# A change to a kernel

A Trainium2 kernel in raw Bass. Each change is traced through the code before it is run; then its result is given, and at the end why.

## The inputs

From the reference program:

~~~python
D_MODEL = 1024
BATCH = 1
SEQ = 1024
DEPTH = 1
D_MIX = D_MODEL
POOL_WINDOWS = (2, 4, 8, 16)
POOL_GROUPS = len(POOL_WINDOWS)
POOL_CH = 64
POOL_WIDTH = POOL_GROUPS * POOL_CH
MAX_WIN = max(POOL_WINDOWS)
HGRN_WIDTH = D_MIX - POOL_WIDTH
HGRN_HEAD_DIM = 128
HGRN_HEADS = HGRN_WIDTH // HGRN_HEAD_DIM
CHUNK = 64
D_FF = 4 * D_MODEL
RMS_EPS = 1e-5
IN_WIDTH = POOL_WIDTH + 4 * HGRN_WIDTH
GRID_W = 64
NA_HEADS = 8
NA_HEAD_DIM = 64
D_ATTN = NA_HEADS * NA_HEAD_DIM
NA_KH = 8
NA_KW = 16
Q_BLOCK_W = 16
K_BLOCK_W = 2 * NA_KW
N_COL_BLOCKS = GRID_W // Q_BLOCK_W
CONV_CH = 512
CONV_K = 31
D_FF_2 = 2816
FFN_CONV_K = 3
D_IN = 3 * D_ATTN + 2 * CONV_CH + 2 * D_MODEL
EPS = 1e-6
NEG = -1e30
_drawn_inputs = setup_inputs
def setup_inputs(seed=0):
    out = dict(first_inputs(seed))
    for name, value in second_inputs(seed + 1).items():
        if name != "x":
            out[name + "_2"] = value
    return out
def setup_inputs(seed=0):
    import zlib
    import numpy as np
    out = dict(_drawn_inputs(seed))
    spreads = {}
    factors = {'b_in_2': 7.935,
     'rpb_2': 7.892,
     'conv_dw_b_2': 8.0,
     'conv_ln_b_2': 21.567,
     'ffn_dw_b_2': 7.827,
     'conv_ln_g_2': 2.672}
    for name, (base, spread) in spreads.items():
        noise = np.random.default_rng([zlib.crc32(name.encode()), seed]).standard_normal(out[name].shape)
        drawn = base * np.exp(spread * noise) if base else spread * noise
        out[name] = __import__('jax').numpy.asarray(drawn.astype(out[name].dtype))
    for name, factor in factors.items():
        out[name] = (out[name] * factor).astype(out[name].dtype)
    return out
~~~

## The kernel

This version passes the check below. Parts that the changes do not touch are left out, as marked.

~~~python
import concourse.bass as bass
from concourse import mybir
from contextlib import ExitStack
F32 = mybir.dt.float32
F32R = mybir.dt.float32r
U32 = mybir.dt.uint32
ACT = mybir.ActivationFunctionType
ALU = mybir.AluOpType
AX = mybir.AxisListType
P = 128
SEQ = 1024
D = 1024
KT = D // P
# ... lines 14 to 35 left out
GROUPS = GRID_W // GROUP_W
UNITS = 2 * GROUPS
# ... lines 38 to 44 left out
CT = CONV_CH // P
# ... lines 46 to 80 left out
T_CB = T_MLP + 4 * MLP_CHUNKS
T_PAIRS = T_CB + CT
T_MERGE = T_PAIRS + 4 * PAIRS
T_OUT2 = T_MERGE + 3 * KT
T_FFN = T_OUT2 + KT
# ... lines 86 to 97 left out
KB = 1024
A_X = BASE
A_HI = A_X + 32 * KB
A_LO = A_HI + 32 * KB
# ... lines 102 to 104 left out
A_CONST = A_WLO + 8 * KB
A_ARENA = A_CONST + 9 * KB
A_END = 229344
def two_blocks(nc, dram, out):
    ctx = ExitStack()
    with ctx:
# ... lines 111 to 116 left out
        h_hi = at("h_hi", [P, KT, SEQ], A_HI, F32R)
        h_lo = at("h_lo", [P, KT, SEQ], A_LO, F32R)
# ... lines 119 to 132 left out
        rinv = at("rinv", [P, SEQ], A_CONST + 5 * KB)
# ... lines 134 to 180 left out
        (sig_cb, q_hi, q_lo, k_hi, k_lo, v_t, v_keys, bias_raw, prob_t, bias, near_mask, prob, u_t, qk32,
         conv_pool) = arena(
            ("sig_cb", [P, CT, SEQ], F32), ("q_hi", [P, SEQ], F32R), ("q_lo", [P, SEQ], F32R),
            ("k_hi", [P, SEQ], F32R), ("k_lo", [P, SEQ], F32R), ("v_t", [P, SEQ], F32),
# ... lines 185 to 188 left out
        conv_hi, att_hi, mix2, sig_a, sig_b = arena(
            ("conv_hi", [P, CT, SEQ], F32R), ("att_hi", [P, PAIRS, SEQ], F32R), ("mix2", [P, KT, SEQ], F32),
# ... lines 191 to 197 left out
        psum = ctx.enter_context(nc.psum_tensor("psum", [P, BANKS, HALF], F32))
        def banks(b, n=2):
            return psum[:, b:b + n, :].rearrange("p b t -> p (b t)")
# ... lines 201 to 208 left out
        def by_row(tile):
            return tile.rearrange("p (r g c) -> p r g c", g=GROUPS, c=GROUP_W)
        def by_group(tile):
            return tile.rearrange("p (g r c) -> p r g c", g=GROUPS, c=GROUP_W)
# ... lines 213 to 215 left out
        tile_done = sem("tile_done")
# ... lines 217 to 248 left out
        mix_split = sem("mix_split")
# ... lines 250 to 301 left out
        v_read = sem("v_read")
# ... lines 303 to 340 left out
        gate_b_read = sem("gate_b_read")
# ... lines 342 to 345 left out
        merged = sem("merged")
# ... lines 347 to 455 left out
        def _(pool):
# ... lines 457 to 462 left out
            def split(n, slot, _):
                pool.wait_ge(weight_loaded[slot], arrived(n, slot))
                if not isinstance(n, int) or n >= 2:
                    pool.wait_ge(tile_done, n - 1)
# ... lines 467 to 480 left out
            def between(n, i, j):
                if n == T_PAIRS + 2:
# ... lines 483 to 490 left out
        def _(pe):
            def product(n, slot, first_bank, hi, lo, part=range(KT), split=None, halves=range(2)):
                pe.wait_ge(weight_split, n + 1)
                for k in part:
                    if split is not None:
                        pe.wait_ge(*split(k))
                    wh = w_hi[:, slot, k * P:(k + 1) * P]
                    wl = w_lo[:, slot, k * P:(k + 1) * P]
                    for j, (w, a) in enumerate(((wh, hi), (wh, lo), (wl, hi))):
                        for t in halves:
                            last = pe.matmul(psum[:, first_bank + t, :], w, a[:, k, t * HALF:(t + 1) * HALF],
                                             start=(k == 0 and j == 0), stop=(k == KT - 1 and j == 2))
                if part[-1] == KT - 1 and halves[-1] == 1:
                    last.then_inc(tile_done, 1)
            def down(n, slot, first_group, hi, lo, after_group=lambda g: None):
                pe.wait_ge(weight_split, n + 1)
                for g in range(8):
# ... lines 508 to 515 left out
                    last.then_inc(down_done if g < 7 else tile_done, 1)
# ... lines 517 to 537 left out
            def pool_product(j, half):
                product(T_POOL + j, j, 2 * j, h_hi, h_lo, split=normed(H_MIX1 + KT * half), halves=[half])
# ... lines 540 to 556 left out
            def project_f(h):
                pe.wait_ge(zv_ready, h)
                product(h * 4 + T_HEADS, 0, 0, h_hi, h_lo)
            def project_q(h, part=range(KT)):
                pe.wait_ge(*((pool_u_ready, 2) if isinstance(h, int) and h == 0 else (zg_ready, h)))
                product(h * 4 + (T_HEADS + 1), 1, 2, h_hi, h_lo, part)
            def project_i(h, part=range(KT)):
                pe.wait_ge(zf_ready, h + 1)
                product(h * 4 + (T_HEADS + 2), 0, 0, h_hi, h_lo, part)
            def project_g(h):
                pe.wait_ge(zq_ready, h + 1)
                product(h * 4 + (T_HEADS + 3), 1, 2, h_hi, h_lo)
# ... lines 569 to 639 left out
            product(T_HEADS, 0, 6, h_hi, h_lo)
# ... lines 641 to 657 left out
            def out_tile(n, slot, part):
                product(n, slot, 2 * slot, h_hi, h_lo, part, split=lambda k: (mix_split, k + 1))
# ... lines 660 to 667 left out
            def project_out(count, first_tile, first_added):
                with pe.Fori(0, count) as i:
                    for s in range(2):
                        pe.wait_ge(x_added, i * 2 + (first_added + s + 1))
                        product(i * 2 + (first_tile + s), s, 2 * s, h_hi, h_lo)
            project_out(KT // 2 - 1, T_OUT1 + 2, 2)
            def up_product(n, slot, tile, read, first_bank):
                pe.wait_ge(read, tile + 1)
                product(n, slot, first_bank, h_hi, h_lo)
# ... lines 677 to 683 left out
            product(T_MLP, 0, 0, h_hi, h_lo, split=normed(H_MLP))
            sum_features(sq_sum, SUMS_MLP + KT - 1, 4)
            product(T_MLP + 1, 1, 2, h_hi, h_lo)
            with pe.Fori(0, MLP_CHUNKS - 2) as i:
                mlp_up_part(i + 1, i * 4 + (T_MLP + 2))
                mlp_down_part(i, i * 4 + (T_MLP + 4))
            mlp_up_part(MLP_CHUNKS - 1, T_CB - 6)
            mlp_down_part(MLP_CHUNKS - 2, T_CB - 4)
            mlp_down_part(MLP_CHUNKS - 1, T_CB - 2, mlp_hi_last, mlp_lo_last)
            product(T_CB, 0, 0, h_hi, h_lo, split=normed(H_MIX2))
            product(T_CB + 1, 1, 2, h_hi, h_lo, range(KT // 2))
            sum_features(sq_sum, SUMS_MIX2 + KT + 3, 4)
            product(T_CB + 1, 1, 2, h_hi, h_lo, range(KT // 2, KT))
            sum_features(sq_sum_gain, SUMS_MIX2 + 2 * KT - 1, 6)
            pe.wait_ge(mean_log, 3)
            product(T_CB + 2, 0, 4, h_hi, h_lo)
            pe.wait_ge(block_mean, 1)
            product(T_CB + 3, 1, 6, h_hi, h_lo)
            def scores(p, s):
                g, head_rows = s // 2, slice(DH * (s % 2), DH * (s % 2 + 1))
                first, n = key_groups(g)
                pe.wait_ge(scores_max, p * UNITS + (s + 1))
                for j, (q, k) in enumerate(((q_hi, k_hi), (q_hi, k_lo), (q_lo, k_hi))):
                    last = pe.matmul(psum[:, 4 + s % 2, 0:n * P], q[head_rows, g * P:(g + 1) * P],
                                     k[head_rows, first * P:(first + n) * P], start=(j == 0), stop=(j == 2))
                last.then_inc(scores_done, 1)
            def turn_probabilities(p, s):
                pe.wait_ge(prob_ready, p * UNITS + (s + 1))
                pe.wait_ge(prob_t_ready, p * UNITS + (s + 1))
                _, n = key_groups(s // 2)
                turn(prob, 6 + s % 2, [prob[:, s % 3, c * P:(c + 1) * P] for c in range(n)], prob_turned)
            def weigh_values(p, s):
                first, n = key_groups(s // 2)
                pe.wait_ge(prob_t_ready, p * UNITS + (s + 3))
                pe.wait_ge(att_ready, p * 4 + (s // 4 + 3))
                for c in range(n):
                    last = pe.matmul(psum[:, (s // 4) % 2, (s % 4) * P:(s % 4 + 1) * P], v_keys[:, first + c, :],
                                     prob_t[:, s % 2, c * P:(c + 1) * P], start=(c == 0), stop=(c == n - 1))
                last.then_inc(prob_t_used, 1)
            pe.wait_ge(cb_read, 2)
            product(T_PAIRS, 0, 2, h_hi, h_lo)
            with pe.Fori(0, PAIRS) as p:
                pe.wait_ge(att_ready, p * 4 + 4)
                product(p * 4 + (T_PAIRS + 1), 1, 0, h_hi, h_lo)
# ... lines 728 to 745 stand in the diff
                    if s >= 4:
                        weigh_values(p, s - 4)
                    if s >= UNITS:
                        k = 2 * (s - UNITS)
                        product(p * 4 + (T_PAIRS + 4), 0, 2, h_hi, h_lo, range(k, k + 2))
            def gate_a(d, n, slot, part=range(KT)):
                pe.wait_ge(gate_a_read, d)
                product(n, slot, 2, h_hi, h_lo, part)
            def gate_b(d, n, slot, part=range(KT)):
                if not isinstance(d, int) or d >= 1:
                    pe.wait_ge(gate_b_read, d)
                product(n, slot, 0, h_hi, h_lo, part)
            def both_branches(d, n, slot):
                pe.wait_ge(weight_split, n + 1)
                for branch, split, read, bank, hi, lo in ((0, PAIRS, branch_a, 4, att_hi, att_lo),
                                                          (1, PAIRS + CT, branch_b, 6, conv_hi, conv_lo)):
                    pe.wait_ge(branch_split, split)
                    pe.wait_ge(read, d + 1)
                    for k in range(4):
                        at_k = slice((4 * branch + k) * P, (4 * branch + k + 1) * P)
                        wh, wl = w_hi[:, slot, at_k], w_lo[:, slot, at_k]
                        for j, (w, a) in enumerate(((wh, hi), (wh, lo), (wl, hi))):
                            for t in range(2):
                                last = pe.matmul(psum[:, bank + t, :], w, a[:, k, t * HALF:(t + 1) * HALF],
                                                 start=(k == 0 and j == 0), stop=(k == 3 and j == 2))
                last.then_inc(tile_done, 1)
            def merge_step(d, n, slot):
                gate_a(d + 1, n, slot)
                gate_b(d + 1, n + 1, 1 - slot)
                both_branches(d, n + 2, slot)
            pe.wait_ge(att_ready, 4 + 4 * PAIRS)
            def sum_channels(src, added, first_bank, done):
                pe.wait_ge(ln_added, added)
                for t in range(2):
                    last = pe.matmul(psum[:, first_bank + t, :], ones[:, :], src[:, t * HALF:(t + 1) * HALF],
                                     start=True, stop=True)
                last.then_inc(done, 1)
            gate_b(0, T_MERGE + 1, 1)
            sum_channels(ln_inv, CT - 1, 4, ln_summed)
            gate_a(1, T_MERGE + 2, 0)
            sum_channels(ln_sq[:, 0, :], 2 * (CT - 1), 6, ln_var)
            gate_b(1, T_MERGE + 3, 1)
            both_branches(0, T_MERGE + 4, 0)
            merge_step(1, T_MERGE + 5, 1)
            with pe.Fori(1, KT // 2 - 1) as i:
                for s in range(2):
# ... lines 792 to 797 stand in the diff
            def ffn_up_part(c, n):
                for j in range(4):
                    up_product(n + j, j % 2, c * 4 + j, ffn_read, 2 * (j % 2))
            def ffn_down_part(c, n, after_group=lambda j, g: None, hi=ffn_hi, lo=ffn_lo):
                pe.wait_ge(act_split, c * 2 + (2 * MLP_CHUNKS + 4))
                for j in range(2):
                    down(n + j, j, c * 16 + (16 * MLP_CHUNKS + 8 * j), hi, lo,
                         lambda g: after_group(j, g))
            product(T_FFN, 0, 0, h_hi, h_lo, split=normed(H_FFN))
            sum_features(sq_sum, SUMS_FFN + KT - 1, 4)
            product(T_FFN + 1, 1, 2, h_hi, h_lo)
            for j in range(2, 4):
                up_product(T_FFN + j, j % 2, j, ffn_read, 2 * (j % 2))
            with pe.Fori(0, FFN_CHUNKS - 2) as i:
                ffn_up_part(i + 1, i * 6 + (T_FFN + 4))
                ffn_down_part(i, i * 6 + (T_FFN + 8))
            ffn_up_part(FFN_CHUNKS - 1, T_END - 8)
            ffn_down_part(FFN_CHUNKS - 2, T_END - 4)
            def turn_back(d):
                pe.wait_ge(down_added, 4 + 16 * (MLP_CHUNKS + FFN_CHUNKS - 1) + 2 * (d + 1))
                if d >= 2:
                    pe.wait_ge(y_copied, d - 1)
                turn(x_t, 2 * (d % 2), [x_t[:, d, t * P:(t + 1) * P] for t in range(KT)], y_turned)
            def after_group(j, g):
                group = 8 * j + g
                if group >= 4 and group % 2 == 0:
                    turn_back(group // 2 - 2)
            ffn_down_part(FFN_CHUNKS - 1, T_END - 2, after_group, ffn_hi_last, ffn_lo_last)
            turn_back(KT - 2)
            turn_back(KT - 1)
            pe.wait_ge(sq_summed, SUMS_OUT + KT - 1)
            for t in range(KT):
                last = pe.matmul(psum[:, 4, t:t + 1], sq_sum[:, t * P:(t + 1) * P], ones[:, 0:1], start=True, stop=True)
            last.then_inc(norm_summed, 1)
        @block.scalar
        def _(act):
            def square(d, first_sum, part=slice(0, SEQ)):
                if d > SQ_SLOTS:
                    act.wait_ge(sq_summed, first_sum + d - SQ_SLOTS)
                dst = sq[:, d % SQ_SLOTS, part] if d else sq_sum[:, part]
                act.activation(dst, x_t[:, d, part], ACT.Square).then_inc(sq_ready, 1)
            def inverse(m, norm, eps):
                act.wait_ge(norm_summed, norm)
                act.activation(rinv[:, :], banks(4), ACT.Ln, scale=1.0 / D, bias=eps[:, :]).then_inc(mean_log, 1)
                act.wait_ge(mean_log, m + 1)
                act.activation(rinv[:, :], rinv[:, :], ACT.Exp, scale=-0.5).then_inc(rinv_ready, 1)
            def hi_part(d, gain, part=slice(0, SEQ)):
                act.activation(h_hi[:, d, part], x_t[:, d, part], ACT.Copy, scale=gain).then_inc(h_hi_ready, 1)
# ... lines 846 to 892 left out
            for j in range(2):
                act.wait_ge(pool_mixed, j + 1)
                act.activation(mix1[:, j, :], banks(4 + 2 * j), ACT.Copy,
                               scale=col("pool_scale", j)).then_inc(pool_ready, 1)
            def mix_hi(d, mix, ready):
                act.wait_ge(*ready)
                act.activation(h_hi[:, d, :], mix[:, d, :], ACT.Copy).then_inc(mix_hi_ready, 1)
            def mix1_hi(d):
                mix_hi(d, mix1, (pool_ready, d + 1) if d < 2 else (y_ready, d))
            def head(h, last):
# ... lines 903 to 929 left out
                if last:
                    act.wait_ge(tile_done, T_OUT1)
# ... lines 932 to 936 left out
                act.activation(v_tok[:, :, :].rearrange("p c v -> p (c v)"), banks(6), ACT.Copy).then_inc(v_ready, 1)
# ... lines 938 to 945 left out
                act.activation(kd_tok[:, :, :].rearrange("p c k -> p (c k)"), banks(6), ACT.Copy)\
                   .then_inc(kd_tok_ready, 1)
                act.wait_ge(o_done, h + 1)
                act.activation(e_t[:, 1, :], banks(6), ACT.Square).then_inc(o_sq, 1)
                act.wait_ge(o_mean, h + 1)
                act.activation(e_t[:, 0, :], banks(4), ACT.Ln, scale=1.0 / P, bias=eps1[:, :]).then_inc(o_log, 1)
# ... lines 952 to 959 left out
            for n in SPLIT_BY_ACT:
                act.wait_ge(weight_loaded[n % 2], arrived(n, n % 2))
                act.wait_ge(tile_done, n - 1)
                act.activation(w_hi[:, n % 2, :], w_raw[:, n % 2, :], ACT.Copy).then_inc(weight_hi, 1)
            def split_activations(a, hi, first, after):
                if after is not None:
                    act.wait_ge(tile_done, after)
# ... lines 967 to 973 left out
            def next_norm(m, norm, first_added, first_sum, last_use, gain, eps):
# ... lines 975 to 977 left out
                act.wait_ge(tile_done, last_use)
# ... lines 979 to 1002 left out
            act.wait_ge(tile_done, T_CB - 2)
# ... lines 1004 to 1013 left out
            act.activation(rinv1[:, :], banks(4), ACT.Ln, scale=1.0 / D, bias=eps1[:, :]).then_inc(mean_log, 1)
            act.wait_ge(mean_log, 3)
            act.activation(rinv[:, :], rinv1[:, :], ACT.Exp, scale=-1.0)
            act.activation(rinv1[:, :], rinv1[:, :], ACT.Exp, scale=-0.5).then_inc(block_rinv1, 1)
            act.wait_ge(block_mean, 1)
            act.activation(rinv[:, :], rinv[:, :], ACT.Ln, scale=1.0 / D, bias=eps2[:, :]).then_inc(mean_log, 1)
            act.wait_ge(mean_log, 4)
            act.activation(rinv[:, :], rinv[:, :], ACT.Exp, scale=-0.5).then_inc(rinv_ready, 1)
# ... lines 1022 to 1032 left out
            with act.Fori(0, PAIRS) as p:
                act.wait_ge(scores_max, p * UNITS + 2)
# ... lines 1035 to 1059 left out
                for s in range(UNITS + 5):
                    if s < UNITS:
                        act.wait_ge(neg_max_ready, p * UNITS + (s + 1))
# ... lines 1063 to 1065 left out
                    if s == 1:
                        act.wait_ge(v_tiles_turned, p + 1)
                        act.activation(v_keys[:, :, :].rearrange("p g v -> p (g v)"), banks(2), ACT.Copy)\
                           .then_inc(v_tiles_ready, 1)
                    if 2 <= s < UNITS + 2:
                        u = s - 2
                        act.wait_ge(prob_turned, p * UNITS + (u + 1))
                        act.wait_ge(prob_t_used, p * UNITS + (u + 1))
# ... lines 1074 to 1077 left out
                    if s >= 5 and (s - 5) % 4 == 3:
                        b = (s - 5) // 4
                        act.wait_ge(x_spilled, 16 * (1 + SPILLS))
                        act.wait_ge(prob_t_used, p * UNITS + (2 + 4 * b + 4))
                        for j in range(2):
                            half = slice(DH * j, DH * (j + 1))
                            dst = att_t[half, bass.ds(p, 1), :].rearrange("p a (r g c) -> p g (a r) c", g=GROUPS, c=GROUP_W)
                            src = psum[half, b % 2, :].rearrange("p (g j r c) -> p g j r c", g=2, j=2, c=GROUP_W)
                            last = act.activation(dst[:, 2 * b:2 * b + 2, :, :], src[:, :, j, :, :], ACT.Identity,
                                                  bias=v_bias[half, bass.ds(p, 1)])
                        last.then_inc(att_ready, 1)
            act.wait_ge(att_ready, 4 + 4 * PAIRS)
            act.wait_ge(scores_done, UNITS * PAIRS)
            def gate_a(d, slot):
                act.wait_ge(gate_a_read, d + 1)
                act.activation(sig_a[:, slot, :], sig_a[:, slot, :], ACT.Sigmoid, bias=col("b_in_2", d + GA2 // P))\
                   .then_inc(gate_a_ready, 1)
            def gate_b(d):
                act.wait_ge(gate_b_read, d + 1)
                act.activation(sig_b[:, :], sig_b[:, :], ACT.Sigmoid, bias=col("b_in_2", d + GB2 // P))\
                   .then_inc(gate_b_ready, 1)
            for c in range(PAIRS):
                act.activation(att_hi[:, c, :], att_t[:, c, :], ACT.Copy).then_inc(branch_hi, 1)
            act.wait_ge(ln_summed, 1)
            act.activation(ln_mean[:, :], banks(4), ACT.Copy, scale=1.0 / CONV_CH).then_inc(ln_mean_ready, 1)
            for c in range(CT):
                act.wait_ge(ln_centred, c + 1)
                act.activation(ln_sq[:, c, :], conv_t[:, c, :], ACT.Square).then_inc(ln_sq_ready, 1)
            gate_a(0, 0)
            gate_b(0)
            act.wait_ge(ln_var, 1)
            act.activation(ln_inv[:, :], banks(6), ACT.Ln, scale=1.0 / CONV_CH, bias=eps2[:, :]).then_inc(ln_log, 1)
            act.wait_ge(ln_log, 1)
            act.activation(ln_inv[:, :], ln_inv[:, :], ACT.Exp, scale=-0.5).then_inc(ln_inv_ready, 1)
            for c in range(CT):
                act.wait_ge(ln_scaled, c + 1)
                act.activation(conv_t[:, c, :], conv_t[:, c, :], ACT.Silu, scale=col("conv_ln_g_2", c),
                               bias=col("conv_ln_b_2", c)).then_inc(ln_silu, 1)
                act.wait_ge(ln_silu, c + 1)
                act.activation(conv_hi[:, c, :], conv_t[:, c, :], ACT.Copy).then_inc(branch_hi, 1)
            with act.Fori(0, KT // 2 - 1) as i:
                for s in range(2):
# ... lines 1120 to 1129 stand in the diff
            def ffn_middle(c):
                for j in range(2):
                    for part, buf in enumerate((ffn_gate, ffn_val)):
                        act.wait_ge(ffn_read, c * 4 + (2 + 2 * j + part + 1))
                        act.wait_ge(act_ready, c * 2 + (2 * MLP_CHUNKS + j))
                        k = c * 2 + (part * FT2 + j)
                        act.activation(buf[:, :], ffn_z[:, part, :], ACT.Identity, scale=col("ffn_dw_w_2/1", k),
                                       bias=col("ffn_dw_b_2", k)).then_inc(ffn_mid, 1)
                    act.wait_ge(ffn_right, c * 4 + (2 * j + 1))
                    act.activation(ffn_gate[:, :], ffn_gate[:, :], ACT.Gelu).then_inc(ffn_gelu, 1)
            next_norm(4, 5, 2 + KT, SUMS_FFN, T_FFN, "norm2_g_2", eps2)
            ffn_middle(0)
            split_activations(ffn_a, ffn_hi, 2 * MLP_CHUNKS, None)
            with act.Fori(0, FFN_CHUNKS - 2) as i:
                ffn_middle(i + 1)
                split_activations(ffn_a, ffn_hi, i * 2 + (2 * MLP_CHUNKS + 2), i * 6 + (T_FFN + 10))
            ffn_middle(FFN_CHUNKS - 1)
            split_activations(ffn_a, ffn_hi_last, 2 * (MLP_CHUNKS + FFN_CHUNKS) - 2, None)
            act.wait_ge(tile_done, T_END - 2)
            act.dma_start(out_gain[:, :], bass.AP(dram["norm_f_g_2"].tensor, 0, [[0, P], [1, D]]))\
               .then_inc(out_gain_loaded, 16)
            def take_back(d):
                act.wait_ge(y_turned, d + 1)
                act.activation(y_tok[:, :, d * P:(d + 1) * P], banks(2 * (d % 2)).rearrange("p (t f) -> p t f", f=P),
                               ACT.Copy).then_inc(y_copied, 1)
            for d in range(KT):
                act.wait_ge(down_added, 4 + 16 * (MLP_CHUNKS + FFN_CHUNKS - 1) + 2 * (d + 1))
                square(d, SUMS_OUT)
                if d >= 2:
                    take_back(d - 2)
            take_back(KT - 2)
            take_back(KT - 1)
            act.wait_ge(norm_summed, 6)
            act.activation(out_inv[:, :], psum[:, 4, 0:KT], ACT.Ln, scale=1.0 / D, bias=eps2[:, :]).then_inc(mean_log, 1)
            act.wait_ge(mean_log, 6)
            act.activation(out_inv[:, :], out_inv[:, :], ACT.Exp, scale=-0.5).then_inc(out_inv_ready, 1)
        @block.vector
        def _(dve):
            dve.sem_inc(down_added, 4)
            dve.sem_inc(x_added, 2)
# ... lines 1170 to 1178 left out
            for free in (branch_a, branch_b, merged):
# ... lines 1180 to 1186 left out
            def lo_part(d, gain, first, part=slice(0, SEQ)):
                dve.wait_ge(h_hi_ready, first + d + 1)
                dve.scalar_tensor_tensor(h_lo[:, d, part], x_t[:, d, part], gain, h_hi[:, d, part].bitcast(F32),
# ... lines 1190 to 1214 left out
            def take(z, n, bank, ready):
                dve.wait_ge(tile_done, n + 1)
                dve.tensor_tensor(z[:, :], banks(bank), rinv[:, :], ALU.mult).then_inc(ready, 1)
# ... lines 1218 to 1227 left out
            for j in range(2):
                dve.wait_ge(tile_done, T_POOL + j + 1)
                dve.tensor_tensor(pool_u[:, j, POOL_PAD:], banks(2 * j), rinv[:, :], ALU.mult).then_inc(pool_u_ready, 1)
# ... lines 1231 to 1270 left out
            def mix_lo(m, d, mix):
                dve.wait_ge(mix_hi_ready, KT * m + d + 1)
                dve.tensor_tensor(h_lo[:, d, :], mix[:, d, :], h_hi[:, d, :].bitcast(F32),
                                  ALU.subtract).then_inc(mix_split, 1)
            def head(h, last):
# ... lines 1276 to 1287 left out
                def merge_diagonal():
# ... lines 1289 to 1291 left out
                    dve.copy_predicated(s_t[:, :].rearrange("p (c t) -> p c t", t=CHUNK), mask,
                                        banks(6).rearrange("p (c t) -> p c t", t=CHUNK)).then_inc(level_merged, 1)
                def merge(l, bank):
                    n, s = CHUNK >> (l + 1), 1 << l
                    dve.wait_ge(level_merged, h * (LEVELS + 1) + (l + 1))
                    dve.wait_ge(level_done, h * (LEVELS + 1) + (l + 2))
                    dve.sem_inc(dve_passed, 1)
                    keys = CHUNK if l < LEVELS - 1 else CHUNK // 2
                    mask = pair_mask[0:keys, l * CHUNK // 2:(l + 1) * CHUNK // 2].bitcast(U32)\
                        .rearrange("p (n s) -> p n s", s=s).unsqueeze(1).to_broadcast([keys, NC, n, s])
                    right = s_t[0:keys, :].rearrange("p (c n two s) -> p c n two s", c=NC, two=2, s=s)[:, :, :, 1, :]
                    dve.copy_predicated(right, mask, psum[0:keys, bank, :].rearrange("p (c n s) -> p c n s", c=NC, s=s))\
                       .then_inc(level_merged, 1)
                def begin_mix(*tiles):
                    if last:
                        for d in tiles:
                            mix_lo(0, d, mix1)
# ... lines 1309 to 1317 left out
                merge(0, 4)
# ... lines 1319 to 1321 left out
                merge(1, 5)
# ... lines 1323 to 1330 left out
                merge(2, 4)
                move(4)
                merge(3, 5)
                move(5)
                merge(4, 6)
                move(6)
                merge(5, 4)
                if not last:
                    take_q(h + 1)
                merge(6, 5)
# ... lines 1341 to 1356 left out
                dve.tensor_tensor(e_t[:, 1, :], banks(6), e_t[:, 0, :], ALU.mult).then_inc(o_scaled, 1)
# ... lines 1358 to 1366 left out
            mix_lo(0, KT - 1, mix1)
            def add_out(first_tile, first_sum, first_ready, gain, first_h):
                for d in range(KT):
                    dve.wait_ge(tile_done, first_tile + d + 1)
                    if d == KT - 1:
                        dve.wait_ge(x_back_last, 16)
                    dve.tensor_tensor(x_t[:, d, :], x_t[:, d, :], banks(2 * (d % 2)), ALU.add).then_inc(x_added, 1)
# ... lines 1374 to 1381 left out
            def add_down(c, n, first_chunk, after_group=lambda g: None):
                for part in range(2):
                    for g in range(8):
                        if g < 7:
                            dve.wait_ge(down_done, c * 14 + (14 * first_chunk + 7 * part + g + 1))
                        else:
                            dve.wait_ge(tile_done, n + (part + 1))
# ... lines 1389 to 1396 left out
            def mlp_relu(c, n):
                for j in range(2):
                    dve.wait_ge(tile_done, n + (j + 1))
                    dve.wait_ge(act_split, c * 2 + (j + 1))
                    dve.scalar_tensor_tensor(mlp_a[:, j, :], banks(2 * j), 0.0, rinv[:, :], ALU.max, ALU.mult)\
# ... lines 1402 to 1443 left out
            dve.tensor_tensor(rinv[:, :], rinv[:, :], banks(6), ALU.mult).then_inc(block_mean, 1)
            dve.wait_ge(rinv_ready, 3)
            dve.tensor_tensor(rinv[:, :], rinv[:, :], rinv1[:, :], ALU.mult).then_inc(rinv_ready, 1)
            dve.wait_ge(rinv_ready, 4)
            for c in range(CT):
                dve.wait_ge(tile_done, T_CB + c + 1)
                dve.tensor_tensor(sig_cb[:, c, :], banks(2 * c), rinv[:, :], ALU.mult).then_inc(cb_read, 1)
# ... lines 1451 to 1458 left out
            with dve.Fori(0, PAIRS) as p:
                def convolve(taps):
                    acc = conv_t[:, bass.ds(p, 1), :].rearrange("p a t -> p (a t)")
                    for tap in taps:
                        w = col("conv_dw_w_2", p * CONV_K + tap)
                        if tap == 0:
                            dve.tensor_scalar(acc, u_t[:, 0:SEQ], w, col("conv_dw_b_2", p), ALU.mult, ALU.add)\
                               .then_inc(conv_step, 1)
                        else:
                            dve.wait_ge(conv_step, p * CONV_STEPS + tap)
                            dve.scalar_tensor_tensor(acc, u_t[:, tap:tap + SEQ], w, acc, ALU.mult, ALU.add)\
                               .then_inc(conv_step, 1)
                u = u_t[:, CONV_PAD:CONV_PAD + SEQ]
                dve.wait_ge(tile_done, p * 4 + (T_PAIRS + 1))
                dve.tensor_tensor(u, banks(2), rinv[:, :], ALU.mult).then_inc(u_read, 1)
                dve.wait_ge(u_read, p + 1)
                dve.wait_ge(cb_ready, CT)
                dve.scalar_tensor_tensor(u, u, col("b_in_2", p + CA2 // P),
                                         sig_cb[:, bass.ds(p, 1), :].rearrange("p a t -> p (a t)"),
                                         ALU.add, ALU.mult).then_inc(u_ready, 1)
                dve.wait_ge(u_ready, p + 1)
                dve.wait_ge(x_spilled, 16 * (1 + SPILLS))
                convolve(range(0, 5))
                dve.wait_ge(tile_done, p * 4 + (T_PAIRS + 2))
                dve.tensor_tensor(by_group(qk32[:, :]), by_row(banks(0)), by_row(rinv[:, :]), ALU.mult)\
                   .then_inc(q_read, 1)
                dve.wait_ge(mask_loaded, 16)
                dve.wait_ge(bias_loaded, p * 16 + 16)
                dve.tensor_tensor(bias[:, :, 0:5:2, :], bias_raw[:, :, :, :],
                                  near_mask[:, 0:1, :].unsqueeze(1).to_broadcast([P, 2, 3, P]), ALU.add)
                dve.tensor_tensor(bias[:, :, 1:4:2, :], bias_raw[:, :, 0:3:2, :],
                                  near_mask[:, 1:3, :].unsqueeze(1).to_broadcast([P, 2, 2, P]),
                                  ALU.add).then_inc(bias_ready, 1)
                convolve(range(5, 7))
                dve.wait_ge(q_hi_ready, p + 1)
                dve.tensor_tensor(q_lo[:, :], qk32[:, :], q_hi[:, :].bitcast(F32), ALU.subtract).then_inc(q_split, 1)
                convolve(range(7, 11))
                dve.wait_ge(q_split, p + 1)
                dve.wait_ge(tile_done, p * 4 + (T_PAIRS + 3))
                dve.tensor_tensor(by_group(qk32[:, :]), by_row(banks(2)), by_row(rinv[:, :]), ALU.mult)\
                   .then_inc(k_read, 1)
                convolve(range(11, 13))
# ... lines 1501 to 1509 stand in the diff
                        dve.wait_ge(scores_done, p * UNITS + (s + 1))
                        dve.sem_inc(dve_passed, 1)
                        g, j = s // 2, s % 2
                        first, n = key_groups(g)
                        at_b, step = {0: (2, 2), GROUPS - 1: (0, 2)}.get(g, (1, 1))
                        dve.tensor_tensor_reduce(
                            out=prob[:, s % 3, 0:n * P].rearrange("p (m k) -> p m k", k=P),
                            in0=psum[:, 4 + s % 2, 0:n * P].rearrange("p (m k) -> p m k", k=P),
                            in1=bias[:, j, at_b:at_b + step * (n - 1) + 1:step, :], scale=1.0, scalar=3 * NEG,
                            op0=ALU.add, op1=ALU.max, accum_out=row_max[:, s % 2:s % 2 + 1]).then_inc(scores_max, 1)
# ... lines 1520 to 1525 stand in the diff
                        dve.wait_ge(prob_exp, p * UNITS + (u + 1))
                        dve.reciprocal(row_inv[:, u % 2:u % 2 + 1], row_sum[:, u % 2:u % 2 + 1]).then_inc(inv_ready, 1)
                        dve.wait_ge(inv_ready, p * UNITS + (u + 1))
                        dve.tensor_scalar(prob[:, u % 3, 0:n], prob[:, u % 3, 0:n], row_inv[:, u % 2:u % 2 + 1], None,
                                          ALU.mult).then_inc(prob_ready, 1)
                convolve(range(DVE_TAPS - 7, DVE_TAPS))
                dve.wait_ge(conv_step, p * CONV_STEPS + DVE_TAPS)
                dve.wait_ge(tap_added, p * (POOL_TAPS - 1) + (POOL_TAPS - 1))
                acc = conv_t[:, bass.ds(p, 1), :].rearrange("p a t -> p (a t)")
                dve.tensor_tensor(acc, acc, conv_pool[:, :], ALU.add).then_inc(conv_step, 1)
            dve.wait_ge(conv_step, CONV_STEPS * CT)
            dve.wait_ge(prob_turned, UNITS * PAIRS)
            for c in range(1, CT):
                if c >= 2:
                    dve.wait_ge(ln_added, c - 1)
                dve.tensor_tensor(ln_inv[:, :], conv_t[:, 0, :] if c == 1 else ln_inv[:, :], conv_t[:, c, :],
                                  ALU.add).then_inc(ln_added, 1)
            def gate_a(d, n, slot):
                dve.wait_ge(tile_done, n + 1)
                dve.wait_ge(merged, d if not isinstance(d, int) or d >= 1 else 1)
                dve.tensor_tensor(sig_a[:, slot, :], banks(2), rinv[:, :], ALU.mult).then_inc(gate_a_read, 1)
            def gate_b(d, n):
                dve.wait_ge(tile_done, n + 1)
                dve.wait_ge(merged, d + 1)
                dve.tensor_tensor(sig_b[:, :], banks(0), rinv[:, :], ALU.mult).then_inc(gate_b_read, 1)
            gate_a(0, T_MERGE, 0)
            for c in range(PAIRS):
                dve.wait_ge(branch_hi, c + 1)
                dve.tensor_tensor(att_lo[:, c, :], att_t[:, c, :], att_hi[:, c, :].bitcast(F32), ALU.subtract)\
                   .then_inc(branch_split, 1)
            dve.wait_ge(ln_mean_ready, 1)
            for c in range(CT):
                dve.tensor_tensor(conv_t[:, c, :], conv_t[:, c, :], ln_mean[:, :], ALU.subtract).then_inc(ln_centred, 1)
            for c in range(1, CT):
                dve.wait_ge(ln_sq_ready, c + 1)
                if c >= 2:
                    dve.wait_ge(ln_added, CT - 1 + c - 1)
                dve.tensor_tensor(ln_sq[:, 0, :], ln_sq[:, 0, :], ln_sq[:, c, :], ALU.add).then_inc(ln_added, 1)
            gate_b(0, T_MERGE + 1)
            dve.wait_ge(ln_inv_ready, 1)
            for c in range(CT):
                dve.tensor_tensor(conv_t[:, c, :], conv_t[:, c, :], ln_inv[:, :], ALU.mult).then_inc(ln_scaled, 1)
            for c in range(CT):
                dve.wait_ge(branch_hi, PAIRS + c + 1)
                dve.tensor_tensor(conv_lo[:, c, :], conv_t[:, c, :], conv_hi[:, c, :].bitcast(F32), ALU.subtract)\
                   .then_inc(branch_split, 1)
            def merge(d, n, slot):
                dve.wait_ge(tile_done, n + 1)
                dve.wait_ge(gate_a_ready, d + 1)
                dve.tensor_tensor(sig_a[:, slot, :], sig_a[:, slot, :], banks(4), ALU.mult).then_inc(branch_a, 1)
                dve.wait_ge(gate_b_ready, d + 1)
                dve.tensor_tensor(sig_b[:, :], sig_b[:, :], banks(6), ALU.mult).then_inc(branch_b, 1)
                dve.wait_ge(branch_a, d + 2)
                dve.wait_ge(branch_b, d + 2)
                dst = mix2[:, d, :] if isinstance(d, int) else \
                    mix2[:, bass.ds(d, 1), :].rearrange("p a t -> p (a t)")
                dve.tensor_tensor(dst, sig_a[:, slot, :], sig_b[:, :], ALU.add).then_inc(merged, 1)
            def merge_step(d, n, slot):
                gate_a(d + 1, n, 1 - slot)
                merge(d, n + 2, slot)
                gate_b(d + 1, n + 1)
# ... lines 1587 to 1595 stand in the diff
            add_out(T_OUT2, SUMS_FFN, 4 * KT, "norm2_g_2", H_FFN)
            def ffn_read_out(c, n, j):
                for part in range(2):
                    tile = c * 4 + (2 * j + part)
                    dve.wait_ge(tile_done, n + (2 * j + part + 1))
                    if not isinstance(c, int) or j == 1:
                        dve.wait_ge(ffn_right, tile - 1)
                    dve.tensor_tensor(ffn_z[:, part, :], banks(2 * part), rinv[:, :], ALU.mult).then_inc(ffn_read, 1)
            def ffn_steps(c, j):
                def tap(part, buf, left):
                    tile, k = c * 4 + (2 * j + part), c * 2 + (part * FT2 + j)
                    if left:
                        dve.wait_ge(ffn_mid, tile + 1)
                        dve.scalar_tensor_tensor(buf[:, 1:], ffn_z[:, part, 0:SEQ - 1], col("ffn_dw_w_2/0", k),
                                                 buf[:, 1:], ALU.mult, ALU.add).then_inc(ffn_left, 1)
                    else:
                        dve.wait_ge(ffn_left, tile + 1)
                        dve.scalar_tensor_tensor(buf[:, 0:SEQ - 1], ffn_z[:, part, 1:], col("ffn_dw_w_2/2", k),
                                                 buf[:, 0:SEQ - 1], ALU.mult, ALU.add).then_inc(ffn_right, 1)
                def gate():
                    dve.wait_ge(ffn_gelu, c * 2 + (j + 1))
                    dve.wait_ge(ffn_right, c * 4 + (2 * j + 2))
                    dve.tensor_tensor(ffn_a[:, j, :], ffn_gate[:, :], ffn_val[:, :], ALU.mult).then_inc(act_ready, 1)
                return [lambda: tap(0, ffn_gate, True), lambda: tap(0, ffn_gate, False),
                        lambda: tap(1, ffn_val, True), lambda: tap(1, ffn_val, False), gate]
            def ffn_first(c, n):
                ffn_read_out(c, n, 0)
                for step in ffn_steps(c, 0):
                    step()
                ffn_read_out(c, n, 1)
            dve.wait_ge(rinv_ready, 5)
            ffn_first(0, T_FFN)
            for step in ffn_steps(0, 1):
                step()
            lo_activations(ffn_a, ffn_hi, ffn_lo, 2 * MLP_CHUNKS)
            def ffn_second(c, n, more=None):
                steps = ffn_steps(c + 1, 1)
                if more is not None:
                    steps += [lambda: None, more]
                add_down(c, n, MLP_CHUNKS, lambda g: steps[g]() if g < len(steps) else None)
# ... lines 1636 to 1690 left out
~~~

## The check

Each version is built for the chip and then run in the instruction-level simulator with its race detector on. The run must end, and the outputs must be finite and agree with the reference within bounds. A version can fail by a data race, a semaphore race, a deadlock, NaN or inf, wrong values, a read of memory that it has not written, or a refusal by the build. The simulator fills memory that was never written with NaN and refuses most reads of bytes that still belong to an earlier tile. The race detector takes semaphore waits and drains, with what follows from them, as order. Queue order serves between TensorE's matmuls and transposes, except in the row-tile case below; on another engine it does not order a compute instruction's write after an earlier compute instruction's read, whatever the distance. It also counts as data races, when nothing orders them, two engines on one PSUM bank and 32-partition quadrant, reads included; two matmuls from different row tiles of one tiling mode into one bank and quadrant; and two Pool instructions in which different Q7 cores both read or both write the same 16 partitions, the cores being counted from each operand's start partition. A wait on an engine's compute instruction covers its earlier compute instructions. Most reads of SBUF or PSUM bytes last written under another tensor's name are refused, padding included.

## Change 1, to the kernel above

~~~diff
--- before.py
+++ after.py
@@ -728,18 +728,21 @@
                 pe.wait_ge(u_read, p + 1)
                 product(p * 4 + (T_PAIRS + 2), 0, 2, h_hi, h_lo)
                 pe.wait_ge(q_read, p + 1)
-                product(p * 4 + (T_PAIRS + 3), 1, 0, h_hi, h_lo)
+                product(p * 4 + (T_PAIRS + 3), 1, 0, h_hi, h_lo, range(KT - 1))
                 pe.wait_ge(cb_read, CT)
                 pe.wait_ge(q_split, p + 1)
                 pe.wait_ge(k_split, p + 1)
-                for s in range(UNITS + 4):
-                    if s < UNITS:
-                        scores(p, s)
-                    if s == 1:
+                for s in range(2):
+                    scores(p, s)
+                product(p * 4 + (T_PAIRS + 3), 1, 0, h_hi, h_lo, [KT - 1])
+                for s in range(2, UNITS + 4):
+                    if s == 2:
                         pe.wait_ge(k_read, p + 1)
                         pe.wait_ge(v_read, p + 1)
                         turn(v_t, 2, [v_t[:, g * P:(g + 1) * P] for g in range(GROUPS)], v_tiles_turned)
-                    if 2 <= s < UNITS + 2:
+                    if s < UNITS:
+                        scores(p, s)
+                    if s < UNITS + 2:
                         turn_probabilities(p, s - 2)
                     if s == 4:
                         pe.wait_ge(v_tiles_ready, p + 1)
@@ -792,6 +795,7 @@
                     merge_step(i * 2 + s, i * 6 + (T_MERGE + 2 + 3 * s), s)
             merge_step(KT - 2, T_OUT2 - 4, 0)
             both_branches(KT - 1, T_OUT2 - 1, 1)
+            pe.wait_ge(gate_b_read, KT)
             product(T_OUT2, 0, 0, h_hi, h_lo, split=lambda k: (mix_split, KT + k + 1))
             product(T_OUT2 + 1, 1, 2, h_hi, h_lo)
             project_out(KT // 2 - 1, T_OUT2 + 2, KT + 2)
@@ -1120,10 +1124,11 @@
                     gate_a(i * 2 + (s + 1), (s + 1) % 2)
                     gate_b(i * 2 + (s + 1))
             gate_a(KT - 1, 1)
+            act.wait_ge(tile_done, T_OUT2 - 2)
+            for d in range(KT - 2):
+                mix_hi(d, mix2, (merged, d + 2))
             gate_b(KT - 1)
-            act.wait_ge(tile_done, T_OUT2 - 2)
-            for d in range(KT - 1):
-                mix_hi(d, mix2, (merged, d + 2))
+            mix_hi(KT - 2, mix2, (merged, KT))
             act.wait_ge(tile_done, T_OUT2)
             act.dma_start(x_t[:, :, :].rearrange("p d t -> p (d t)"), x_spill).then_inc(x_back, 16)
             mix_hi(KT - 1, mix2, (merged, KT + 1))
@@ -1501,9 +1506,6 @@
                 dve.wait_ge(k_hi_ready, p + 1)
                 dve.tensor_tensor(k_lo[:, :], qk32[:, :], k_hi[:, :].bitcast(F32), ALU.subtract).then_inc(k_split, 1)
                 convolve(range(13, DVE_TAPS - 7))
-                dve.wait_ge(tile_done, p * 4 + (T_PAIRS + 4))
-                dve.tensor_tensor(by_group(v_t[:, :]), by_row(banks(0)), by_row(rinv[:, :]), ALU.mult)\
-                   .then_inc(v_read, 1)
                 dve.wait_ge(bias_ready, p + 1)
                 for s in range(UNITS + 1):
                     if s < UNITS:
@@ -1520,6 +1522,10 @@
                         dve.wait_ge(scores_max, p * UNITS + (s + 3))
                         dve.tensor_scalar(neg_max[:, s % 2:s % 2 + 1], row_max[:, s % 2:s % 2 + 1], -1.0, None,
                                           ALU.mult).then_inc(neg_max_ready, 1)
+                    if s == 1:
+                        dve.wait_ge(tile_done, p * 4 + (T_PAIRS + 4))
+                        dve.tensor_tensor(by_group(v_t[:, :]), by_row(banks(0)), by_row(rinv[:, :]), ALU.mult)\
+                           .then_inc(v_read, 1)
                     if s >= 1:
                         u = s - 1
                         n = key_groups(u // 2)[1] * P
@@ -1587,9 +1593,12 @@
             with dve.Fori(0, KT // 2 - 1) as i:
                 for s in range(2):
                     merge_step(i * 2 + s, i * 6 + (T_MERGE + 2 + 3 * s), s)
-            merge_step(KT - 2, T_OUT2 - 4, 0)
-            for d in range(KT - 1):
+            gate_a(KT - 1, T_OUT2 - 4, 1)
+            for d in range(KT - 2):
                 mix_lo(1, d, mix2)
+            merge(KT - 2, T_OUT2 - 2, 0)
+            gate_b(KT - 1, T_OUT2 - 3)
+            mix_lo(1, KT - 2, mix2)
             merge(KT - 1, T_OUT2 - 1, 1)
             mix_lo(1, KT - 1, mix2)
             dve.wait_ge(x_back, 32)
~~~

### Trace

1. Hunks in order.
 - PE pair loop: V tile `p * 4 + (T_PAIRS + 3)` (slot 1, banks 0-1) is cut into k 0..6 and k 7, with `scores` 0 and 1 (banks 4, 5) between. The `v_t` turn (banks 2-3) moves ahead of `scores(2)`.
 - PE tail: new `pe.wait_ge(gate_b_read, KT)` before `product(T_OUT2, ...)`, banks 0-1.
 - ACT tail: `mix_hi` 0..5 moves ahead of `gate_b(KT - 1)`; `mix_hi` 6 comes after it. Touches `h_hi`, `sig_b`, `mix_hi_ready`.
 - DVE pair loop: the `v_t` read-out of banks 0-1 leaves its place before `bias_ready`.
 - DVE pair loop: it reappears at `s == 1`, after `neg_max`.
 - DVE tail: `merge_step(KT - 2)` is opened up, with `mix_lo` 0..5 between `gate_a(7)` and `merge(6)`, and `mix_lo` 6 after `gate_b(7)`.

2. Does the cut V product count and accumulate correctly? `if part[-1] == KT - 1 and halves[-1] == 1` is false for `range(7)` (6) and true for `[7]`, so `tile_done` rises once. `start` is true only at k=0, j=0 and `stop` only at k=7, j=2. Between the parts only banks 4 and 5 are written. By the Trainium skill's PSUM page a starting matmul clears bits of its own bank only, so the open group in banks 0-1 survives. T_PAIRS+4 keeps its number, since it follows in queue order.

3. Do `scores` 0 and 1 collide with anything across row tiles? s=0 uses rows 0-63 into bank 4, s=1 rows 64-127 into bank 5. The V matmuls use full rows into banks 0-1. No bank is shared by the two row tiles, and the neighbouring `scores(2)` into bank 4 uses rows 0-63 again.

4. Can the pair loop deadlock? With p=0, DVE waits `scores_max >= s + 3` right after its reduce s, so two increments precede the loop. `scores(0)` asks 1 and `scores(1)` asks 2: both pass. Their operands need `q_split` and `k_split`, which DVE issues before its s loop. PE then finishes V and waits `v_read`. DVE at s=0 needs `scores_done` 1, at s=1 needs 2, then `tile_done` T_PAIRS+4, which PE gives without waiting for DVE's s=1 work. `v_read` rises; PE turns `v_t`, then `scores(2)` asks `scores_max` 3, given by reduce 0. DVE goes on at s=1 to `prob_exp` 1, which ACT gives from `neg_max_ready` 1 at its s=0. ACT at s=1 waits `v_tiles_turned` 1 after exp 1; PE has it before `scores(2)`. `turn_probabilities(0)` needs `prob_ready` 1, given. At p=1 the totals are 16 higher and `scores(1, 0)` asks 17, while 18 are reached once the last reduce lands. No cycle on printed lines. At the last trips, s=16..19 runs no scores and s < 18 bounds the turns exactly as before.

5. Does V finishing later block a weight split? `split` waits `tile_done, n - 1`. For n=T_PAIRS+4 that is T_PAIRS+3, the K tile; for n=T_PAIRS+5 it is T_PAIRS+4, the V tile. The latter weight is the next pair's Q. Completion of V now hangs on `q_split` and `k_split`, reached by DVE through `bias_loaded`, `q_hi_ready`, `k_hi_ready` and its own taps; DVE itself awaits Pool's `tap_added` only at the end of the pair. ACT's lines for q and k, Pool's order and the bias loader are left out. No printed wait makes them need V first.

6. Are the prob slots still safe? Slot s%3: reduce 3 overwrites slot 0, read by turn 0. In the new order turn 0 stands before `scores(3)` and DVE waits `scores_done` 4, which covers it. For `neg_max` s=2, slot 0, exp 0 must have read it: DVE waited `prob_exp` 1 at s=1, after the V read. The insertion does not take that wait away.

7. Banks 0-1 and `v_t` around the moved read. Before it, ACT's reads of the previous pair's attention in banks 0-1 are ordered by PE's `att_ready, p * 4 + 4` ahead of Q, and V follows `q_read`. After it, the next write to bank 0 is `weigh_values(0)` at s=4, behind PE's `v_read` wait at s=2. ACT's banks 2-3 copy waits `v_tiles_turned`. The turn's write to banks 2-3 waits `k_read`. As to `v_t`, the write in pair p comes after `tile_done` of V(p), later in the PE queue than the turn of pair p-1, so the write after read is ordered. The read of `v_t` waits `v_read`. Closed.

8. Tail: may ACT overwrite `h_hi` early? The readers are gate_a(7), tile T_OUT2-4, and gate_b(7), tile T_OUT2-3. `act.wait_ge(tile_done, T_OUT2 - 2)` covers both. The branches T_OUT2-2 and T_OUT2-1 read `att_*` and `conv_*`. DVE's `h_lo` writes follow `mix_hi_ready, KT + d + 1`, hence the same wait. `merged` starts at 1; `mix_hi` 5 asks 7, given by merge(5), and `mix_hi` 6 asks KT = 8, given by merge(6).

9. Tail progress. PE: gate_a(7) asks `gate_a_read` 7, gate_b(7) asks `gate_b_read` 7, both from DVE's loop end (i=2, s=1), so `tile_done` reaches T_OUT2-2 without DVE's tail. ACT: gate_a(7) asks `gate_a_read` 8, DVE's first tail instruction; then `mix_hi` 0..5. DVE `mix_lo` 0..5 ask KT+1..KT+6, given. merge(6) asks `tile_done` T_OUT2-1 (PE's branches(6) ask `branch_a` 7, from merge(5)) and `gate_b_ready` 7, done in ACT's loop. Then gate_b(7), `gate_b_read` 8, ACT's sigmoid, `mix_hi` 6, `mix_lo` 6, merge(7). PE's branches(7) ask `branch_a` and `branch_b` 8, from merge(6). No cycle.

10. Why would PE need a new wait? `mix_split` KT+1 no longer implies that DVE has read gate_b(7) out of banks 0-1. `pe.wait_ge(gate_b_read, KT)`: one increment per d, 8 in all, no initial one (PE's `gate_b(d)` asks d to prove d-1 read). It is met exactly after gate_b(7). Bank 2 for T_OUT2+1: gate_a(7)'s read lies earlier on DVE, covered by the same wait. Is bank 4 or 6 touched by T_OUT2? No.

11. `sig_a`, `sig_b` and the x reload. gate_a(7) writes slot 1 after `merged` 7, which merge(5) gives. gate_b(7) writes `sig_b` after `merged` 8. The x reload still waits `tile_done, T_OUT2`, and `mix_lo` 7 read `mix2` after that point before the change too. `mix_lo` 6 may now run beside the reload, but it reads `mix2` and `h_hi` and writes `h_lo`, the same tensors as `mix_lo` 7. `h_hi` and `h_lo` have their own bases A_HI and A_LO beyond A_X's 32 KB. `mix2`'s base is left out, but it has to survive the reload for tile 7. The slices are equal-sized parts of one tensor, and a reload of all of `x_t` would need `mix2` to overlap only partly for 6 to differ from 7. No printed line shows that.

12. Weighing. The riskiest new accesses are T_OUT2's write of banks 0-1, closed by `gate_b_read, KT`, and the late V read-out, closed by `v_read` ahead of `weigh_values`. What remains is unseen lines: Pool order, ACT's pair head and the `mix2` address. The forecast is a pass.

Verdict before the run: it passes the check (chance of passing: 88 in 100).

### Result

The version passed the check.

## Why change 1 passed

A near version failed with a data race:

~~~text
PsumBankConflict: PSUM bank conflict (core 0): PE WRITE(psum) and the earlier DVE READ(psum) both use PSUM bank 0, partitions 0-31, and nothing orders them: the earlier instruction is DVE instruction #1237 and engine PE is only synchronized with DVE instructions through #1235.
Prior Instruction I-8853 : DVE TensorTensor wait:S[merged]>=8 out=[dt.float32@sig_b_139_set:[[1024, 128], [1, 1024]]] in=[dt.float32@psum_set:[[4096, 128], [1, 1024]], dt.float32@rinv_72_set:[[1024, 128], [1, 1024]]] op=AluOpType.mult  update:S[gate_b_read]++1
[cut]
~~~

From that version to this one:

~~~diff
--- before.py
+++ after.py
@@ -796,4 +796,5 @@
             merge_step(KT - 2, T_OUT2 - 4, 0)
             both_branches(KT - 1, T_OUT2 - 1, 1)
+            pe.wait_ge(gate_b_read, KT)
             product(T_OUT2, 0, 0, h_hi, h_lo, split=lambda k: (mix_split, KT + k + 1))
             product(T_OUT2 + 1, 1, 2, h_hi, h_lo)
~~~

The weak place is T_OUT2's write into banks 0-1. Before the change, DVE ran `merge_step(KT - 2, T_OUT2 - 4, 0)`, which includes `gate_b(7)`, ahead of every `mix_lo(1, d, mix2)`. PE's wait `(mix_split, KT + k + 1)` at k=0 therefore also covered `gate_b(7)`'s read of `banks(0)`.

The change puts `mix_lo` 0 to 5 first, so `mix_split` KT+1 is reached before that read. PE's latest DVE knowledge then likely comes from `branch_b` 8 in `merge(6)`: instruction #1235, followed by the `merged` add and by `gate_b(7)` as #1237. The near version's message fits: its DVE read waits `merged` >= 8, multiplies psum by rinv into `sig_b` and updates `gate_b_read`. The message does not print which PE write collides; it is likely T_OUT2's first matmul.

`pe.wait_ge(gate_b_read, KT)` restores the order. DVE makes one increment per d from 0 to 7, so 8 is met only after `gate_b(7)`. No cycle follows, since `gate_b(7)` needs only `merged` 8 and tile T_OUT2-3. The deciding rule comes from the check and the message: two engines on one bank and quadrant need an order. The PSUM page gives the same hazard for the chip.

In the pair loop, `pe.wait_ge(v_read, p + 1)` before the turn keeps `weigh_values` off banks 0-1.

The trace in hindsight. Step 10 decided it: it names the lost cover of `mix_split` KT+1 and the count of 8, the near run confirms the first, and the count holds on recount. Step 9's order of the tail holds on recount.

Step 1 is false in "The `v_t` turn (banks 2-3) moves ahead of `scores(2)`". The old loop ran the turn at s == 1, after `scores(1)` and so already ahead of `scores(2)`; only the last part of V now comes between `scores(1)` and the turn.

Step 11 is false in "`mix_lo` 6 may now run beside the reload". It could before too: ACT issued the reload after `mix_hi` 6 and `tile_done` T_OUT2, and tile T_OUT2-1 needed only `merge(6)`, not `mix_lo` 6. Its argument about a partly overlapping `mix2` is a guess, as the address is left out.

Steps 4 and 5 rested on left-out ACT, Pool and loader lines, and step 8 on the unprinted initial increment of `merged`. The pass settles these doubts for the simulator; a chip is not run.

To carry over. When work whose semaphore gates a later matmul is moved ahead of a PSUM read on the same engine, check whether that wait still covers the read of the bank the matmul overwrites, and if not, which wait does.
